# A change to a kernel

A Trainium2 kernel in Tile. Each change is traced through the code before it is run; then its result is given, and at the end why.

## The inputs

From the reference program:

~~~python
D_MODEL = 1024
BATCH = 1
SEQ = 512
DEPTH = 1
DEC_BATCH = 1
DEC_SEQ = 32
PAST_LEN = 256
CHUNK = 64
N_META = 16
Q_BLOCK = 128
EPS = 1e-6
GLA_HEADS = 4
GLA_DK = 64
GLA_DV = 128
GLA_RANK = 16
GLA_TAU = 16.0
GLA_QK = GLA_HEADS * GLA_DK
GLA_V = GLA_HEADS * GLA_DV
FOX_HEADS = 8
FOX_DH = 64
FOX_W = FOX_HEADS * FOX_DH
FORGET_BIAS_INIT = 4.0
D_FF = 4 * D_MODEL
SPLIT_SIZES = (GLA_QK, GLA_QK, GLA_V, GLA_V, GLA_RANK, FOX_W, FOX_W, FOX_W, FOX_HEADS, D_MODEL, D_MODEL)
D_IN = GLA_QK + GLA_QK + GLA_V + GLA_V + GLA_RANK + FOX_W + FOX_W + FOX_W + FOX_HEADS + D_MODEL + D_MODEL
NEG = -1e30
kernel_name = 'hybrid_gla_fox_stream_step'
_drawn_inputs = setup_inputs
def setup_inputs(seed: int = 0) -> dict:
    key = jax.random.key(seed)
    ks = jax.random.split(key, 24)
    f32 = jnp.float32
    nrm = lambda k, shape, scale: jax.random.normal(k, shape, f32) * scale
    return {
        'x_prompt': nrm(ks[0], (BATCH, SEQ, D_MODEL), 1.0),
        'x_sample': nrm(ks[1], (DEC_BATCH, DEC_SEQ, D_MODEL), 1.0),
        'cache_fox_k': nrm(ks[2], (DEPTH, DEC_BATCH, FOX_HEADS, PAST_LEN, FOX_DH), 1.0),
        'cache_fox_v': nrm(ks[3], (DEPTH, DEC_BATCH, FOX_HEADS, PAST_LEN, FOX_DH), 1.0),
        'cache_fox_logf': jax.nn.log_sigmoid(FORGET_BIAS_INIT + nrm(ks[4], (DEPTH, DEC_BATCH, FOX_HEADS, PAST_LEN), 1.0)),
        'state_gla': nrm(ks[5], (DEPTH, DEC_BATCH, GLA_HEADS, GLA_DK, GLA_DV), 1.0),
        'meta_tokens': nrm(ks[6], (N_META, D_MODEL), 1.0),
        'norm_mix': 1.0 + nrm(ks[7], (DEPTH, D_MODEL), 0.05),
        'w_in': nrm(ks[8], (DEPTH, D_MODEL, D_IN), D_MODEL ** -0.5),
        'w_gla_gate': nrm(ks[9], (DEPTH, GLA_RANK, GLA_QK), GLA_RANK ** -0.5),
        'b_gla_gate': nrm(ks[10], (DEPTH, GLA_QK), 0.01),
        'g_gla_norm': 1.0 + nrm(ks[11], (DEPTH, GLA_DV), 0.05),
        'b_fox_forget': FORGET_BIAS_INIT + nrm(ks[12], (DEPTH, FOX_HEADS), 0.1),
        'w_branch_gla': nrm(ks[13], (DEPTH, GLA_V, D_MODEL), GLA_V ** -0.5),
        'w_branch_fox': nrm(ks[14], (DEPTH, FOX_W, D_MODEL), FOX_W ** -0.5),
        'w_out': nrm(ks[15], (DEPTH, D_MODEL, D_MODEL), D_MODEL ** -0.5),
        'norm_ffn': 1.0 + nrm(ks[16], (DEPTH, D_MODEL), 0.05),
        'w_up': nrm(ks[17], (DEPTH, D_MODEL, D_FF), D_MODEL ** -0.5),
        'w_down': nrm(ks[18], (DEPTH, D_FF, D_MODEL), D_FF ** -0.5),
        'norm_final': 1.0 + nrm(ks[19], (D_MODEL,), 0.05),
    }
def setup_inputs(seed=0):
    import zlib
    import numpy as np
    out = dict(_drawn_inputs(seed))
    spreads = {}
    factors = {'cache_fox_logf': 5.376, 'b_gla_gate': 8.0, 'g_gla_norm': 3.152}
    for name, (base, spread) in spreads.items():
        noise = np.random.default_rng([zlib.crc32(name.encode()), seed]).standard_normal(out[name].shape)
        drawn = base * np.exp(spread * noise) if base else spread * noise
        out[name] = __import__('jax').numpy.asarray(drawn.astype(out[name].dtype))
    for name, factor in factors.items():
        out[name] = (out[name] * factor).astype(out[name].dtype)
    return out
~~~

## The kernel

This version passes the check below. Parts that the changes do not touch are left out, as marked.

~~~python
from contextlib import ExitStack
import concourse.bass as bass
import concourse.tile as tile
from concourse import mybir
from concourse.masks import make_identity
from concourse._compat import with_exitstack
F32 = mybir.dt.float32
F32R = mybir.dt.float32r
BF16 = mybir.dt.bfloat16
I32 = mybir.dt.int32
AF = mybir.ActivationFunctionType
ALU = mybir.AluOpType
P = 128
D = 1024
KD = D // P
# ... lines 16 to 19 left out
H = 8
# ... lines 21 to 23 left out
EPS = 1e-6
BIG = 1e30
TOK = 576
M0 = 32
TM = TOK - M0
CUT = 320
OC = [(0, CUT - M0), (CUT - M0, TM)]
TT = [(0, 64)] + [(64 + P * i, P) for i in range(4)]
NTT = len(TT)
GQ, GK, GV, GR, GLR, FQ, FK, FV, FF, GA, GB = 0, 256, 512, 1024, 1536, 1552, 2064, 2576, 3088, 3096, 4120
KP = META
PTW = 1664
@with_exitstack
def tile_hybrid_step(
    ctx: ExitStack,
    tc: tile.TileContext,
    x_prompt, x_sample, cache_k, cache_v, cache_logf, state_gla, meta_tokens,
    norm_mix, w_in, w_gate, b_gate, g_gla, b_fox, w_bgla, w_bfox, w_out,
    norm_ffn, w_up, w_down, norm_final,
    o_yp, o_ys, o_kp, o_vp, o_lp, o_sp, o_ks, o_vs, o_ls, o_ss,
):
    nc = tc.nc
    TE, ACT, DVE, POOL, SP = nc.tensor, nc.scalar, nc.vector, nc.gpsimd, nc.sync
    cpool = ctx.enter_context(tc.tile_pool(name="cpool", bufs=1))
    spool = ctx.enter_context(tc.tile_pool(name="spool", bufs=12))
    wpool = ctx.enter_context(tc.tile_pool(name="wpool", bufs=2))
    tpool = ctx.enter_context(tc.tile_pool(name="tpool", bufs=1))
# ... lines 51 to 63 stand in the diff
    BUFS = {"blk": 12, "v": 10, "tmp": 8, "yf": 8, "t2": 4}
    def blk(shape, dtype, name, tag="blk"):
        bp = {"blk": bpool, "v": vpool, "tmp": tpool, "yf": rpool, "t2": rpool}[tag]
        return bp.tile([P] + list(shape), dtype, tag=tag, name=name, bufs=BUFS[tag])
    def tmp(shape, name, dtype=F32):
        return blk(shape, dtype, name, "tmp")
    def small(shape, name, dtype=F32):
        return spool.tile([P] + list(shape), dtype, tag="sml", name=name)
    def psm(name):
        return ps_mm.tile([P, 512], F32, tag="mm", name=name)
    def psa(name):
        return ps_aux.tile([P, 512], F32, tag="aux", name=name)
    def psv(name):
        return ps_s.tile([P, 512], F32, tag="pv", name=name)
    def pss(name):
        return ps_s.tile([P, 512], F32, tag="s", name=name, bufs=2)
    turn = [0]
    def psany(name):
        turn[0] += 1
        return (psm, psa, psm, psv, psm, psa, pss, pss)[turn[0] % 8](name)
# ... lines 84 to 87 left out
    def mm(out, lhsT, rhs, start, stop):
        return TE.matmul(out, lhsT, rhs, start=start, stop=stop, skip_group_check=True)
    def split_hi(out, in_):
        ACT.activation(out, in_, AF.Copy)
    def split_lo(out, in_, hi, eng=None):
        (eng or DVE).tensor_tensor(out, in_, hi.bitcast(F32), ALU.subtract)
    GAP_RB, GAP_GATE, GAP_DECAY, GAP_STATE, GAP_OUT, GAP_HEAD, GAP_LEAD = 8, 7, 4, 16, 12, 8, 18
    ident = cpool.tile([P, P], F32, name="ident")
    make_identity(nc, ident)
# ... lines 97 to 99 left out
    wg = tmp([256], "wg")[0:17]
# ... lines 101 to 104 left out
    xs = [wpool.tile([P, D], F32, tag="raw", name="x_t0", bufs=3)]
    SP.dma_start(xs[0][32:64, :], x_sample[0])
    for a in (0, META):
        SP.dma_start(xs[0][a: a + META, :], meta_tokens)
    g1raw = [sbpool.tile([P, 4, 280], F32, tag="sb", name=f"g1raw{u}") for u in range(2)]
    def load_g1(u):
        for (eng, dst, src, n) in ((SP, 0, GK, 256), (SP, 256, FF, 8), (SP, 264, GLR, 16)):
            eng.dma_start(
                g1raw[u][:, :, dst: dst + n],
                w_in[0, 4 * u * P: 4 * (u + 1) * P, src: src + n].rearrange("(k p) n -> p k n", p=P),
            )
    for t in range(1, NTT):
        xt = ppool.tile([P, D], F32, tag="pt", name=f"x_t{t}")
        SP.dma_start(xt, x_prompt[0, P * (t - 1): P * t, :])
        xs.append(xt)
# ... lines 120 to 122 left out
    warm = tmp([512], "warm", BF16)
    DVE.memset(warm, 0.0)
    pw = psm("ps_warm")
    for _ in range(6):
        mm(pw, warm[:, 0:P], warm, True, True)
    ident_b = cq.tile([P, P], BF16, name="ident_b")
    POOL.tensor_copy(ident_b, ident)
    mask_b = cq.tile([P, P], BF16, name="mask_b")
    POOL.memset(mask_b, 0.0)
    POOL.affine_select(out=mask_b, in_=mask_b, pattern=[[-1, P]], compare_op=ALU.is_ge,
                       fill=BIG, base=0, channel_multiplier=1)
    rep_b = cq.tile([32, 4, 32], BF16, name="rep_b")
    for a in range(4):
        POOL.tensor_copy(rep_b[:, a, :], ident[0:32, 0:32])
    ones_dv = cq.tile([P, P], F32R, name="ones_dv")
    cmat = cq.tile([P, 220], F32R, name="cmat")
    cm = tmp([220], "cm")
# ... lines 140 to 142 left out
    POOL.affine_select(out=sufP, in_=sufP, pattern=[[-1, P]], compare_op=ALU.is_ge,
                       fill=0.0, base=-1, channel_multiplier=1)
# ... lines 145 to 147 left out
    POOL.affine_select(out=sufM[0:32, :], in_=sufM[0:32, :], pattern=[[0, 64]], compare_op=ALU.is_ge,
                       fill=0.0, base=META - 1, channel_multiplier=-1)
# ... lines 150 to 153 left out
    POOL.affine_select(out=indM[0:32, :], in_=indM[0:32, :], pattern=[[0, 2]], compare_op=ALU.is_ge,
                       fill=0.0, base=META - 1, channel_multiplier=-1)
    ones = cq.tile([P, P], F32, name="ones")
    POOL.memset(ones, 1.0)
    ones_d = cpool.tile([P, P], F32, name="ones_d")
    POOL.memset(ones_d, 1.0 / D)
    cdv = tmp([P], "cdv")
    POOL.memset(cdv, 1.0 / P)
    onerow = tmp([SEQ], "onerow")[0:H]
    POOL.memset(onerow, 1.0)
    eps_t = cpool.tile([P, 1], F32, name="eps_t")
    POOL.memset(eps_t, EPS)
# ... lines 166 to 170 left out
    def drain(steps):
        for _ in steps:
            pass
    def go(steps, n):
        for _ in range(n):
            next(steps, None)
# ... lines 177 to 179 left out
    def add_unit(key, parts):
        units.append((key, parts))
    loads = {}
    def unit_load(n):
        raw = loads[n] = wpool.tile([P, KD, P], F32, tag="raw", name=f"wr_{n}", bufs=3)
        k = 0
        for src in units[n][1]:
            kk = src.shape[0] // P
            SP.dma_start(raw[:, k: k + kk, :], src.rearrange("(k p) n -> p k n", p=P))
            k += kk
    def unit_prep(n):
        key, parts = units[n]
        if n not in loads:
            unit_load(n)
        raw = loads.pop(n)
        if parts[0].shape[0] == D and key[0] in IN_KEYS:
            POOL.tensor_tensor(raw, raw, gmix.unsqueeze(2).to_broadcast([P, KD, P]), ALU.mult)
        hi = wpool.tile([P, KD, P], F32R, tag="whi", name=f"wh_{n}", bufs=2)
        lo = wpool.tile([P, KD, P], F32R, tag="wlo", name=f"wl_{n}", bufs=2)
        split_hi(hi, raw)
        split_lo(lo, raw, hi)
        done[key] = (hi, lo)
    nxt = [0]
    def use(key, ahead=1):
        idx = [u[0] for u in units].index(key)
        while nxt[0] < len(units) and nxt[0] <= idx + ahead:
            unit_prep(nxt[0])
            nxt[0] += 1
        return done.pop(key)
    pairw = {}
# ... lines 210 to 219 stand in the diff
                              for c in range(2) for k in range(2)]
        for dst, src in ((u1[:, 0], a11), (u1[:, 1], a22), (u21[:, 0], a21), (u12[:, 0], a12)):
            SP.dma_start(dst, src.rearrange("(k p) n -> p k n", p=P))
        yield
        W = pairs[g] = {}
# ... lines 225 to 233 stand in the diff
            split_lo(l_, src, h_)
            for m, nm in enumerate(names):
                W[nm] = (h_[:, m], l_[:, m])
        s31 = t(pairw["R"], "s31", 2, F32)
        DVE.tensor_tensor(s31, u1, u21.to_broadcast([P, 2, K4, P]), ALU.add)
        yield
        s24 = t(pairw["R"], "s24", 2, F32)
        DVE.tensor_tensor(s24[:, 0], s31[:, 1], u1[:, 0], ALU.add)
# ... lines 242 to 265 stand in the diff
        yield
    def down_prep(c, d):
        n = 2 * len(CHUNKS[c])
        r0 = 256 * CHUNKS[c][0]
        final = c == NCH - 1
        if final:
            raw = wpool.tile([P, n, P], F32, tag="raw", name=f"dr{c}_{d}", bufs=3)
        else:
            raw = blk([n, P], F32, f"dr{c}_{d}", "v")
        SP.dma_start(raw, w_down[0, r0: r0 + P * n, P * d: P * d + P].rearrange("(k p) n -> p k n", p=P))
        yield
        if not final:
            pl, tag, bufs = [pairw["L"]] * 2, "dh dl".split(), 2
        elif d < 2:
            pl, tag, bufs = [wpool] * 2, "whi wlo".split(), 2
        else:
            pl, tag, bufs = [late["yp"]] * 2, "lh ll".split(), KD - 2
        hi, lo = [pl[i].tile([P, n, P], F32R, tag=tag[i], name=f"{tag[i]}{c}_{d}", bufs=bufs) for i in range(2)]
        split_hi(hi, raw)
        split_lo(lo, raw, hi)
        downs[c, d] = (hi, lo)
# ... lines 287 to 297 left out
    TAIL += [(g, d) for d in range(4, KD) for g in ("ga", "gb")]
# ... lines 299 to 302 left out
    for d in range(KD):
        add_unit(("br", d), [w_bgla[0, :, P * d: P * d + P], w_bfox[0, :, P * d: P * d + P]])
    WO_ORDER = (0, 4, 1, 5, 2, 6, 3, 7)
    for d in WO_ORDER:
        add_unit(("wo", d), wcols(w_out, P * d))
    xh = xpool.tile([P, KD, TOK], F32R, tag="x", name="xh")
    xl = xpool.tile([P, KD, TOK], F32R, tag="x", name="xl")
    pp = psa("ps_prm")
    TE.transpose(pp[:, 0:8], prm[0:8, :], ident[0:8, 0:8])
# ... lines 312 to 315 left out
    def late_params():
        pp = psa("ps_prm2")
        TE.transpose(pp[:, 0:9], prm2[0:9, :], ident[0:9, 0:9])
        DVE.tensor_copy(prmT, pp[:, 0:9])
    ss = cpool.tile([P, NTT], F32, name="ss")
    POOL.memset(ss, 0.0)
    g1h, g1l = [], []
    def prep_g1(k):
        if k % 2 == 0:
            g1h.append(blk([2, 280], F32R, f"g1h{k}", "yf"))
            g1l.append(blk([2, 280], F32R, f"g1l{k}", "yf"))
        h_, l_, raw = g1h[k // 2][:, k % 2, :], g1l[k // 2][:, k % 2, :], g1raw[k // 4][:, k % 4, :]
        ACT.activation(h_, raw, AF.Copy, scale=gmix[:, k: k + 1])
        DVE.scalar_tensor_tensor(l_, raw, gmix[:, k: k + 1], h_.bitcast(F32), ALU.mult, ALU.subtract)
    x2 = [tmp([4, P], f"x2_{i}", F32R) for i in range(2)]
    def prep_x(t):
        c0, n = TT[t]
        for hf in range(2):
            ps = psm(f"ps_x{t}_{hf}")
            pv = ps[:, : 4 * n].rearrange("p (k c) -> p k c", k=4)
            for j in range(4):
                k = 4 * hf + j
                TE.transpose(pv[:, j, :], xs[t][:n, P * k: P * k + P], ident[:n, :n])
            dh, dl = [x[:, 4 * hf: 4 * hf + 4, c0: c0 + n] for x in (xh, xl)]
# ... lines 340 to 347 left out
    def sum_squares(t):
        n = TT[t][1]
        junk = tmp([D], f"sqj{t}", BF16)
        if t in (2, 4):
            ACT.activation(junk[:n], xs[t][:n], AF.Square, accum_out=ss[:n, t: t + 1])
        else:
            DVE.tensor_tensor_reduce(junk[:n], xs[t][:n], xs[t][:n], 1.0, 0.0, ALU.mult, ALU.add, ss[:n, t: t + 1])
    def newton(out, y, ms, n, w, name):
# ... lines 356 to 358 left out
        DVE.scalar_tensor_tensor(out, a[:n], 1.5, y[:n], ALU.add, ALU.mult)
    def rsqrt(out, sumsq, n, w, name):
        ms = small([w], name + "_ms")
        DVE.tensor_scalar(ms[:n], sumsq, 1.0 / D, EPS, ALU.mult, ALU.add)
# ... lines 363 to 366 left out
    r = cpool.tile([P, NTT], F32, name="r")
    def token_tile(wh, wl, N, t, ps, kstep=KD):
        c0, n = TT[t]
        i = 0
        if t == 0:
            for b, k in [(b, k) for k0 in range(0, KD, kstep) for b in (wh, wl) for k in range(k0, k0 + kstep)]:
                mm(ps[:, :N], x2[k // 4][:, k % 4, :], b(k), i == 0, i == 2 * KD - 1)
# ... lines 374 to 376 left out
        for a, b, k in [(a, b, k) for k0 in range(0, KD, kstep) for a, b in ((xh, wh), (xl, wh), (xh, wl))
                        for k in range(k0, k0 + kstep)]:
            mm(ps[:n, :N], a[:, k, c0: c0 + n], b(k), i == 0, i == 3 * KD - 1)
            i += 1
            yield
    def evac_tok(dst, t, n, ps, N):
        if t == 0:
            half = tmp([SEQ], "half")
            ACT.activation(half[:n, :N], ps[n: 2 * n, :N], AF.Copy)
            DVE.tensor_tensor(half[:n, :N], ps[:n, :N], half[:n, :N], ALU.add)
            ACT.activation(dst, half[:n, :N], AF.Copy, scale=r[:n, t: t + 1])
        else:
            ACT.activation(dst, ps[:n, :N], AF.Copy, scale=r[:n, t: t + 1])
    def token_major(wh, wl, N, evac, name, order=range(NTT)):
        for t in order:
            n = TT[t][1]
            ps = psm(f"ps_{name}{t}")
            yield from token_tile(wh, wl, N, t, ps)
            evac(t, n, ps)
    g1t = ppool.tile([P, NTT, 284], F32, tag="pt", name="g1t")
    g1 = [g1t[:, t, :] for t in range(NTT)]
    POOL.memset(g1t[:, :, 280:281], 1.0)
    fall = cq.tile([P, NTT, H], F32, name="fall")
    POOL.memset(fall, 0.0)
    def evac_g1(t, n, ps):
        g = g1[t]
        evac_tok(g[:n, 0:280], t, n, ps, 280)
        POOL.tensor_tensor(fall[:n, t, :], g[:n, 256:264], bfb[:n, :], ALU.add)
# ... lines 405 to 407 left out
    for k in range(4, KD):
        prep_g1(k)
    g1ps = []
    for t in range(NTT):
        if t + 1 < NTT:
            prep_x(t + 1)
        g1ps.append((psa, psv, psa, pss, pss)[t](f"ps_g1{t}"))
        drain(token_tile(lambda k: g1h[k // 2][:, k % 2, :], lambda k: g1l[k // 2][:, k % 2, :], 280, t, g1ps[t], 4))
    for t in range(NTT):
        sum_squares(t)
    rsqrt(r, ss, P, NTT, "r1")
# ... lines 419 to 423 left out
    for t, (c0, n) in enumerate(TT):
        evac_g1(t, n, g1ps[t])
    def prep512(col, name, tags):
        hs, ls = [], []
        for u in range(4):
            raw = wpool.tile([P, 2, 512], F32, tag="raw", name=f"{name}raw{u}", bufs=3)
            SP.dma_start(raw, w_in[0, 2 * u * P: 2 * (u + 1) * P, col: col + 512].rearrange("(k p) n -> p k n", p=P))
            for j in range(2):
                h_ = blk([512], F32R, f"{name}h{2 * u + j}", tags[0])
                l_ = blk([512], F32R, f"{name}l{2 * u + j}", tags[1])
                g_ = gmix[:, 2 * u + j: 2 * u + j + 1]
                ACT.activation(h_, raw[:, j, :], AF.Copy, scale=g_)
                DVE.scalar_tensor_tensor(l_, raw[:, j, :], g_, h_.bitcast(F32), ALU.mult, ALU.subtract)
                hs.append(h_)
                ls.append(l_)
        return (lambda k: hs[k]), (lambda k: ls[k])
    gvh, gvl = prep512(GV, "gv", ("blk", "v"))
    gvt = [ppool.tile([P, 3, 512], F32, tag="pt", name=f"gvt{i}") for i in range(2)]
    gv = [gvt[t // 3][:, t % 3, :] for t in range(NTT)]
# ... lines 443 to 445 left out
    go(gv_steps, GAP_RB)
    rb = cq.tile([P, TOK], F32, name="rb")
    for t0, t1 in ((0, 3), (3, 5)):
        a, b = TT[t0][0], TT[t1 - 1][0] + P
        psr = pss(f"ps_rb{t0}")
        for t in range(t0, t1):
            c0, n = TT[t]
            if t % 4 == 0:
                dgs = tmp([4, P], f"dg{t}")
            dg = dgs[:, t % 4, :]
            DVE.tensor_scalar(dg[:n, :n], ident[:n, :n], r[:n, t: t + 1], None, ALU.mult)
            mm(psr[:, c0 - a: c0 - a + n], ones[:n, :], dg[:n, :n], True, True)
        ACT.activation(rb[:, a:b], psr[:, 0: b - a], AF.Copy)
    la_h = sbpool.tile([P, NTT, 256], F32R, tag="sb", name="la_h")
    la_l = sbpool.tile([P, NTT, 256], F32R, tag="sb", name="la_l")
    def gla_gate_steps(t):
        c0, n = TT[t]
        pt = psa(f"ps_glr{t}")
        TE.transpose(pt[:17, :n], g1[t][:n, 264:281], ident[:n, :n])
        gT = tmp([P], f"glrT{t}", F32R)
# ... lines 466 to 471 left out
        mm(pz[:n, 0:256], gT[0:81, :n], wgs, True, True)
        e1 = tmp([256], f"e1_{t}")
# ... lines 474 to 480 left out
    gg = [gla_gate_steps(t) for t in range(NTT)]
    for i in range(NTT + 2):
        for t in (i, i - 2):
            if 0 <= t < NTT:
                next(gg[t])
                go(gv_steps, GAP_GATE)
    def blocks_steps(key, ks, wh, wl, ah, al, spans, evac, psf, both=False):
        last = ks[-1]
        pss_ = [psf(f"ps_{key}_{ci}") for ci in range(len(spans))] if both else None
        todo = [(ci, part) for part in (0, 1) for ci in range(len(spans))] if both else \
               [(ci, part) for ci in range(len(spans)) for part in (0, 1)]
        for ci, part in todo:
            a, b = spans[ci]
            if not both and part == 0:
                ps = psf(f"ps_{key}_{ci}")
            if both:
                ps = pss_[ci]
            i = 0
            for w_, x_ in ((wh, ah), (wl, ah), (wh, al)):
                for k in ks:
                    if (k == last) == bool(part):
                        mm(ps[:, : b - a], w_[:, k, :], x_(k, a, b), part == 0 and i == 0, part == 1 and i == 2)
# ... lines 503 to 506 left out
    def blocks(*args, **kw):
        drain(blocks_steps(*args, **kw))
# ... lines 509 to 513 left out
        yield from blocks_steps("_".join(map(str, key)), range(KD), wh, wl, xhs, xls, spans, evac, psf)
    def proj(*args, **kw):
        drain(proj_steps(*args, **kw))
    pg = psv("ps_gt")
    def totals(t):
        c0, n = TT[t]
# ... lines 520 to 527 left out
    def decays(t):
        c0, n = TT[t]
# ... lines 530 to 537 left out
    def chunk_states(t):
        c0, n = TT[t]
# ... lines 540 to 546 left out
        for c in range(2):
            ch = 2 * t + c
            dst = sblk[ch // 6][:, ch % 6]
# ... lines 550 to 567 left out
    drain(gv_steps)
# ... lines 569 to 592 left out
    for t, (c0, n) in enumerate(TT):
        pl = psl[0][:H, 0:64] if t == 0 else psl[1][:H, c0 - 64: c0 - 64 + n]
# ... lines 595 to 614 left out
    def evac_fv(t, n, ps):
# ... lines 616 to 629 left out
        for g in range(2):
            src = v[:, 256 * g: 256 * g + 256].rearrange("t (h d) -> t h d", h=4)
# ... lines 632 to 655 left out
        def evac_gq(ci, a, b, ps, qa=qa, qb=qb, qs=qs):
# ... lines 657 to 674 left out
    drain(gq[0])
    drain(gq[1])
# ... lines 677 to 680 left out
    def gla_out_steps(name, w, pv, products, dsts):
# ... lines 682 to 685 left out
        sq = tmp([512], "gsq_" + name)
# ... lines 687 to 696 left out
        for dst, view in dsts:
# ... lines 698 to 714 left out
    drain(fv_steps)
# ... lines 716 to 718 left out
    def proj_fk(p):
# ... lines 720 to 731 left out
        for hh in range(2):
            own, oth = slice(64 * hh, 64 * hh + 64), slice(64 - 64 * hh, 128 - 64 * hh)
# ... lines 734 to 765 left out
    def proj_fq(p):
# ... lines 767 to 773 left out
        for hh in range(2):
            own, oth = slice(64 * hh, 64 * hh + 64), slice(64 - 64 * hh, 128 - 64 * hh)
# ... lines 776 to 787 left out
        exps.append(ACT.activation(sb, sb, AF.Exp, bias=m, scale=-1.0, accum_out=rs).ins)
# ... lines 789 to 797 left out
        for tl, src in ((ck, cache_k), (cv, cache_v)):
# ... lines 799 to 805 left out
    def sample_scores(g):
# ... lines 807 to 815 left out
        ps = psv(f"ps_sS{g}")
        for a in range(4):
# ... lines 818 to 820 left out
            mm(ps[32 * a: 32 * a + 32, 0:PAST], q_, kTs[b0: b0 + 64, a // 2, :], True, True)
            mm(ps[32 * a: 32 * a + 32, PAST: PAST + SMP], q_, kS[b0: b0 + 64, h // 2, :], True, False)
        mm(ps[:, PAST: PAST + SMP], rep_b.rearrange("p a b -> p (a b)"), mask_b[0:32, 0:32], False, True)
        sb = tmp([PAST + SMP], f"sbS{g}")
        softmax(sb, score_min(sb, 0, ps[:, 0: PAST + SMP], cb, 3.0e38, f"S{g}"), f"S{g}")
        sgs[g] = (sb, cv)
    def sample_values(g):
        sb, cv = sgs.pop(g)
        pt = psa(f"ps_ptS{g}")
        TE.transpose(pt[:, 0:P], sb[:, 0:P], ident)
        TE.transpose(pt[:, P: 2 * P], sb[:, P: 2 * P], ident)
        TE.transpose(pt[:, 2 * P: 3 * P], sb[:, 160:288], ident)
        pts = tmp([3, P], f"pts{g}")
        ACT.activation(pts, pt[:, 0:384].rearrange("p (a b) -> p a b", a=3), AF.Copy)
        yield
        for a in range(2):
# ... lines 837 to 840 left out
            for kt in range(2):
                mm(pv[:, 0:64], cv[:, kt, P * a: P * a + P], pts[:, kt, 64 * a: 64 * a + 64], kt == 0, False)
            mm(pv[:, 0:64], fvs0[0][:, P * p: P * p + P], pts[:, 2, 64 * a: 64 * a + 64], False, True)
# ... lines 844 to 852 left out
    def head_scores(h):
        p = h // 2
        cb = tmp([META + SEQ], f"cb{h}")
        SP.dma_start(cb, cPd[h].partition_broadcast(P))
        sbt = sbs[h] = sbpool.tile([P, SBO[4]], F32, tag="sb", name=f"sb{h}")
        for i in range(4):
# ... lines 859 to 863 left out
            for a, b in ([(0, w)] if i < 3 else [(0, 400), (400, 528)]):
                ps = pss(f"ps_s{h}_{i}_{a}")
                mm(ps[:, 0: b - a], q_, kh[:, a:b], True, False)
                mm(ps[:, 0: b - a], q_, kl[:, a:b], False, b < w)
                if b == w:
                    mm(ps[:, b - a - P: b - a], ident_b, mask_b, False, True)
                m = score_min(sb, a, ps[:, 0: b - a], cb, m, f"{h}_{i}_{a}")
                if b == w:
                    softmax(sb, m, f"{h}_{i}")
                yield
    def head_values(h):
        p, b0 = h // 2, 64 * (h % 2)
        ptm = ptm2[0]
        sbt = sbs.pop(h)
        pm = psa(f"ps_ptm{h}")
        for i in range(4):
            TE.transpose(pm[:, P * i: P * i + P], sbt[:, SBO[i]: SBO[i] + P], ident)
# ... lines 881 to 885 left out
        for i in range(4):
            pt = psa(f"ps_pt{h}_{i}")
            o = SBO[i] + META
            for j in range(i + 1):
                TE.transpose(pt[:, P * j: P * j + P], sbt[:, o + P * j: o + P * j + P], ident)
            src = pt[:, : P * (i + 1)].rearrange("p (j q) -> p j q", q=P)
            js = slice(i, 4 * i + 1, 3)
            dh, dl = [tl.rearrange("p (b q) -> p b q", q=P)[:, js, :] for tl in (pth, ptl)]
            ACT.activation(dh, src, AF.Copy)
            DVE.tensor_tensor(dl, src, dh.bitcast(F32), ALU.subtract)
            yield
        g, hh = h // 4, h % 4
        po = psv(f"ps_pv{h}")
        mm(po, V[0][g][:, hh, :], ptm, True, False)
        for j in range(4):
            a = 512 * j
            mm(po[:, P * j:], V[j + 1][g][:, hh, :], pth[:, a: a + SEQ - P * j], False, False)
        for j in range(4):
            a = 512 * j
            mm(po[:, P * j:], V[j + 1][g][:, hh, :], ptl[:, a: a + SEQ - P * j], False, j == 3)
        if p not in yfs:
            new_yfs(p)
        lo_ = tmp([SEQ], f"pvt{h}")
        ACT.activation(lo_[0:64, :], po[64:128, :], AF.Copy)
        DVE.tensor_tensor(yfs[p][b0: b0 + 64, SMP:], po[0:64, :], lo_[0:64, :], ALU.add)
        yield
    yfh, yfl = [None] * 4, [None] * 4
    def pair_out(p):
        yfh[p] = blk([TM], F32R, f"yfh{p}", "yf")
        yfl[p] = blk([TM], F32R, f"yfl{p}", "yf")
# ... lines 916 to 918 left out
    def gate_steps(key):
        t = blk([TM], F32, f"{key[0]}{key[1]}", "v" if key[0] != "gr" and key[1] >= 4 else "blk")
        def evac(ci, a, b, ps):
            DVE.tensor_tensor(t[:, a - M0: b - M0], ps, rb[:, a:b], ALU.mult)
        yield from proj_steps(key, evac)
        gates[key] = t
    def fill_steps():
        for key in FILL:
            if key[0] == "fk":
                yield from proj_fk(key[1])
            elif key[0] == "fq":
                yield from proj_fq(key[1])
                ready.add(key[1])
# ... lines 932 to 937 left out
    def fill(n):
        for _ in range(n):
            next(filler, None)
    def attend():
# ... lines 942 to 945 left out
        for h in range(H + 2):
# ... lines 947 to 952 left out
            elif h in (4, 7):
                X = [sv_[h // 5]] * 3
            for i in range(5):
                order += S[i: i + 1]
                if i == 0 and h > 1:
                    order.append(va[h - 2])
                    if h in (5, 9):
                        order.append((h - 3) // 2)
                order += T[i: i + 1]
                order += X[i: i + 1]
            if h in (4, 7):
                order.append((h - 3) // 2)
# ... lines 965 to 979 left out
    def sigmoid(out, in_):
        sigs.append(ACT.activation(out, in_, AF.Sigmoid).ins)
        after(sigs[-1], exps[-6:])
    ygh, ygl = [], []
    for hh in range(GH):
        drain(gate_steps(("gr", hh)))
        gr = gates.pop(("gr", hh))
        sg = tmp([TM], f"sgr{hh}")
# ... lines 988 to 990 left out
        yh, yl = blk([TM], F32R, f"ygh{hh}", "t2"), blk([TM], F32R, f"ygl{hh}", "tmp")
        split_hi(yh, gr)
        split_lo(yl, gr, yh)
        ygh.append(yh)
        ygl.append(yl)
    for key in TAIL[GH:]:
        drain(gate_steps(key))
    mh, ml = [], []
    for d in range(KD):
        sa, sb_ = gates.pop(("ga", d)), gates.pop(("gb", d))
# ... lines 1001 to 1003 left out
        def evac_a(ci, a, b, ps, sa=sa):
            DVE.tensor_tensor(sa[:, a:b], ps, sa[:, a:b], ALU.mult)
        def evac_b(ci, a, b, ps, sb_=sb_):
            DVE.tensor_tensor(sb_[:, a:b], ps, sb_[:, a:b], ALU.mult)
        blocks(f"ya{d}", range(4), wh, wl, lambda k, a, b: ygh[k][:, a:b], lambda k, a, b: ygl[k][:, a:b],
               OC, evac_a, psany)
        blocks(f"yb{d}", range(4, 8), wh, wl, lambda k, a, b: yfh[k - 4][:, a:b], lambda k, a, b: yfl[k - 4][:, a:b],
               OC, evac_b, psany)
        POOL.tensor_tensor(sa, sa, sb_, ALU.add)
        h_, l_ = [blk([TM], F32R, f"m{x}{d}", "blk" if d < 6 else "v") for x in "hl"]
        split_hi(h_, sa)
        split_lo(l_, sa, h_)
        mh.append(h_)
        ml.append(l_)
    mixR.close()
# ... lines 1019 to 1022 left out
    HT = TM // 2
    B11, BM, B21, B22, BT4, BN, BT3 = range(7)
    ffnR = ExitStack()
    hpool = pool(ffnR, "hpool", 4, "right")
    pairw["R"] = pool(ffnR, "wxr", 1, "right")
    hH = [hpool.tile([P, 7, HT], F32R, tag="hh", name=f"hh{j}") for j in range(4)]
    hL = [hpool.tile([P, 7, HT], F32R, tag="hl", name=f"hl{j}") for j in range(4)]
    hs = [None] * KD
    def halves(v):
        return v.rearrange("p (s t) -> p s t", s=2)
    def half_pair(name):
        return pairw["R"].tile([P, 2, HT], F32, tag="ur", name=name, bufs=4)
    def operands(d, late=False):
        j, g = d % 4, gffn[:, d: d + 1]
        H_, L_ = hH[j], hL[j]
        def hi(i, src):
            split_hi(H_[:, i: i + src.shape[1], :], src)
        def lo(i, src):
            split_lo(L_[:, i: i + src.shape[1], :], src, H_[:, i: i + src.shape[1], :])
        if d < 4:
            ba, bb = bts[0] = half_pair(f"ba{j}"), half_pair(f"bb{j}")
            ACT.activation(ba[:, 0, :], hs[d][:, 0:HT], AF.Copy, scale=g)
            ACT.activation(bb[:, 1, :], hs[d][:, HT:], AF.Copy, scale=g)
            DVE.tensor_tensor(ba[:, 1, :], ba[:, 0, :], bb[:, 1, :], ALU.subtract)
            hi(B11, ba)
            lo(B11, ba)
            return
        ba, bb = bts[0]
        b2 = half_pair(f"b2{j}")
# ... lines 1052 to 1096 stand in the diff
    late = {}
    def alloc_ytok():
        ffnR.close()
        yp = pool(ctx, "ypool", 1, "right")
        late["gfin"] = yp.tile([P, D], F32, name="gfin")
        POOL.dma_start(late["gfin"], norm_final.partition_broadcast(P))
# ... lines 1103 to 1118 stand in the diff
            junk = late["yp"].tile([P, 512], F32, tag="fj", name=f"fj{g}_{t}", bufs=2)
            ACT.activation(junk[:n, :w], ps[:n, :w], AF.Square, accum_out=s3[:n, t, g: g + 1])
            DVE.tensor_tensor(ytok[t][:n, P * d0: P * d1], ps[:n, :w], late["gfin"][:n, P * d0: P * d1], ALU.mult)
    s3b = cpool.tile([P, NTT], F32, name="s3b")
    def final_early(t0, t1):
        DVE.tensor_tensor(s3b[:, t0:t1], s3[:, t0:t1, 0], s3[:, t0:t1, 1], ALU.add)
        DVE.tensor_scalar(s3b[:, t0:t1], s3b[:, t0:t1], 1.0 / D, EPS, ALU.mult, ALU.add)
    def final_norm(t0, t1):
        w = t1 - t0
        y, ms, r3 = [small([w], f"r3{x}_{t0}") for x in ("y", "ms", "r")]
        for t in range(t0, t1):
            ACT.activation(y[:, t - t0: t - t0 + 1], s3[:, t, 2:3], AF.Ln, scale=1.0 / D, bias=s3b[:, t: t + 1])
        DVE.scalar_tensor_tensor(ms, s3[:, t0:t1, 2], 1.0 / D, s3b[:, t0:t1], ALU.mult, ALU.add)
        ACT.activation(y, y, AF.Exp, scale=-0.5)
        newton(r3, y, ms, P, w, f"r3{t0}")
        for t in range(t0, t1):
            n = OT[t][1]
            yt = ytok[t]
            sc = r3[:n, t - t0: t - t0 + 1]
            c1 = 600
# ... lines 1139 to 1145 stand in the diff
        for j in range(4):
# ... lines 1147 to 1183 stand in the diff
        go(prep, 1)
# ... lines 1185 to 1191 stand in the diff
        yield
        Y = psm(f"ps_y{g}")
        yv = Y[:, :HT]
        product(Y, W["a12"], B21, True)
        go(prep, 1)
        DVE.tensor_tensor(fa[:, 0, :], yv, fa[:, 0, :], ALU.add)
# ... lines 1198 to 1203 stand in the diff
        ACT.activation(fb[:, 0, :], xv, AF.Copy)
        DVE.scalar_tensor_tensor(fb, fb, 0.0, fb, ALU.min, ALU.mult)
        def rest():
            split_hi(uh[:, 2:4, :], fb)
            split_lo(ul[:, 2:4, :], fb, uh[:, 2:4, :])
        tail.append(rest)
        yield
    us = {}
    dn = [(c, d) for c in range(NCH) for d in range(KD)]
    dpreps = {}
    def dstart(i):
        if i < len(dn):
            dpreps[i] = down_prep(*dn[i])
            go(dpreps[i], 1)
    def u_tile(c, k):
        return [u[:, 2 * (k % 2): 2 * (k % 2) + 2, :].rearrange("p s t -> p (s t)") for u in us[CHUNKS[c][k // 2]]]
    def down(i):
        c, d = dn[i]
        if i + 1 < 8 * (NCH - 1):
            go(dpreps[i + 1], 1)
        dstart(i + 2)
        wh, wl = downs.pop((c, d))
        psf = (psa, pss)[d % 2]
        pd = [psf(f"ps_dn{c}_{d}_{ci}") for ci in range(2)]
        K = 2 * len(CHUNKS[c])
        old, new = range(K - 2), range(K - 2, K)
        for ci, ks in (((0, old), (1, old), (0, new), (1, new)) if d == 0 else ((0, range(K)), (1, range(K)))):
            a, b = OC[ci]
            for k in ks:
                uh, ul = u_tile(c, k)
                for m, (w_, x_) in enumerate(((wh, uh), (wl, uh), (wh, ul))):
                    mm(pd[ci][:, : b - a], w_[:, k, :], x_[:, a:b], k == 0 and m == 0, k == K - 1 and m == 2)
        for ci in range(2):
            evac_down(c, d, ci, pd[ci])
    def evac_down(c, d, ci, ps):
        a, b = OC[ci]
        w = b - a
        if c == 0:
            if ci == 0:
                acc[d] = blk([TM], F32, f"acc{d}", "v")
            ACT.activation(acc[d][:, a:b], ps[:, :w], AF.Copy)
# ... lines 1245 to 1265 stand in the diff
    dstart(1)
# ... lines 1267 to 1280 stand in the diff
    while tail:
# ... lines 1282 to 1287 stand in the diff
        wh, wl = downs[c, d]
        for k in ks:
            uh, ul = u_tile(c, k)
            for m, (w_, x_) in enumerate(((wh, uh), (wl, uh), (wh, ul))):
                mm(ps[:, : b - a], w_[:, k, :], x_[:, a:b], k == 0 and m == 0, k == K - 1 and m == 2)
    def last_ps(d, ci):
# ... lines 1294 to 1309 stand in the diff
    prep_last(2)
    for d in range(KD):
        if d < 2:
            ps = first[d]
            last(d, 0, ps, range(K - 2, K))
        else:
            ps = last_ps(d, 0)
            last(d, 0, ps, range(K))
        rest_a = last_evac(d, 0, ps)
        prep_last(d + 3)
        if 4 <= d < 7:
            final_part(0, [d - 4])
    for d in range(KD):
        ps = last_ps(d, 1)
        if d < KD - 1:
            last(d, 1, ps, range(K))
        else:
# ... lines 1327 to 1336 stand in the diff
            final_part(0, T1)
# ... lines 1338 to 1343 stand in the diff
        'norm_mix', 'w_in', 'w_gla_gate', 'b_gla_gate', 'g_gla_norm', 'b_fox_forget', 'w_branch_gla',
        'w_branch_fox', 'w_out', 'norm_ffn', 'w_up', 'w_down', 'norm_final']
_OUTS = [((1, 512, 1024), 'float32'), ((1, 32, 1024), 'float32'), ((1, 1, 8, 528, 64), 'float32'),
         ((1, 1, 8, 528, 64), 'float32'), ((1, 1, 8, 528), 'float32'), ((1, 1, 4, 64, 128), 'float32'),
         ((1, 1, 8, 32, 64), 'float32'), ((1, 1, 8, 32, 64), 'float32'), ((1, 1, 8, 32), 'float32'),
         ((1, 1, 4, 64, 128), 'float32')]
def kernel(**inputs):
    import numpy as _np
    import concourse.bacc as _bacc
    import concourse.tile as _tile
    from concourse import mybir as _mybir
    from concourse.bass_utils import run_bass_kernel_spmd as _run
    nc = _bacc.Bacc("TRN2", target_bir_lowering=False, num_devices=1)
    arrays, args = {}, []
    for name in _INS:
        a = _np.ascontiguousarray(inputs[name])
        arrays[f"in_{name}_dram"] = a
        args.append(nc.dram_tensor(f"in_{name}_dram", a.shape, _mybir.dt.from_np(a.dtype), kind="ExternalInput").ap())
    for i, (shape, dtype) in enumerate(_OUTS):
        dt = _mybir.dt.from_np(_np.dtype(dtype))
        args.append(nc.dram_tensor(f"out_{i}_dram", shape, dt, kind="ExternalOutput").ap())
# ... lines 1365 to 1368 left out
~~~

## The check

Each version is built for the chip and then run in the instruction-level simulator with its race detector on. The run must end, and the outputs must be finite and agree with the reference within bounds. A version can fail by a data race, a semaphore race, a deadlock, NaN or inf, wrong values, a read of memory that it has not written, or a refusal by the build. The simulator fills memory that was never written with NaN and refuses most reads of bytes that still belong to an earlier tile. Tile gives a tile its slot at its first write; tiles of one tag take their slots in the order in which the code first writes them, while other ready work may be reordered; a deadlock over slots is found when the kernel is built.

## Change 1, to the kernel above

~~~diff
--- before.py
+++ after.py
@@ -51,13 +51,13 @@
     vpool = ctx.enter_context(tc.tile_pool(name="vpool", bufs=1))
     def pool(stack, name, bufs, side):
         return stack.enter_context(tc.tile_pool(name=name, bufs=bufs, side=side, reuse_waits="tile"))
-    mixR, mixL = ExitStack(), ExitStack()
+    mixR, mixL, mixX = ExitStack(), ExitStack(), ExitStack()
     cq = pool(mixR, "cq", 1, "right")
     rpool = pool(mixR, "rpool", 1, "right")
     ppool = pool(mixR, "ppool", 4, "right")
     sbpool = pool(mixR, "sbpool", 2, "right")
-    xpool = pool(mixL, "xpool", 2, "left")
     bpool = pool(mixL, "bpool", 1, "left")
+    xpool = pool(mixX, "xpool", 2, "left")
     ps_mm = ctx.enter_context(tc.tile_pool(name="ps_mm", bufs=3, space=bass.MemoryType.PSUM))
     ps_aux = ctx.enter_context(tc.tile_pool(name="ps_aux", bufs=2, space=bass.MemoryType.PSUM))
     ps_s = ctx.enter_context(tc.tile_pool(name="ps_s", bufs=1, space=bass.MemoryType.PSUM))
@@ -210,10 +210,14 @@
     pairs = {}
     K4 = KD // 2
     def pair_prep(g):
-        u1 = wpool.tile([P, 2, K4, P], F32, tag="raw", name=f"wr1_{g}", bufs=3)
+        if g == 0:
+            u = pairw["Z"].tile([P, 4, K4, P], F32, tag="u0", name="u0", bufs=1)
+            u1, u21, u12 = u[:, 0:2], u[:, 2:3], u[:, 3:4]
+        else:
+            u1 = wpool.tile([P, 2, K4, P], F32, tag="raw", name=f"wr1_{g}", bufs=3)
         if g == 1:
             u21, u12 = [blk([1, K4, P], F32, f"wr2{x}_{g}", "v") for x in "ab"]
-        else:
+        elif g > 1:
             u2 = wpool.tile([P, 2, K4, P], F32, tag="raw", name=f"wr2_{g}", bufs=3)
             u21, u12 = u2[:, 0:1], u2[:, 1:2]
         a11, a12, a21, a22 = [w_up[0, 512 * k: 512 * k + 512, P * (2 * g + c): P * (2 * g + c) + P]
@@ -225,9 +229,8 @@
         def t(pl, tag, m=2, dtype=F32R, bufs=1):
             return pl.tile([P, m, K4, P], dtype, tag=tag, name=f"{tag}_{g}", bufs=bufs)
         def one(nm):
-            if g == 0 and nm in ("s2", "s3", "s4"):
-                return [blk([1, K4, P], F32R, f"{nm}{x}_{g}", "v") for x in "hl"]
-            return t(pairw["L"], nm + "h", 1), t(pairw["L"], nm + "l", 1)
+            pl = pairw["Z"] if g == 0 else pairw["L"]
+            return t(pl, nm + "h", 1), t(pl, nm + "l", 1)
         def split(tiles, i, names, src):
             h_, l_ = [x[:, i: i + len(names)] for x in tiles]
             split_hi(h_, src)
@@ -242,24 +245,21 @@
         if g == 0:
             DVE.tensor_tensor(s24[:, 1], s24[:, 0], u12[:, 0], ALU.add)
             yield
+            for nm, src in (("a11", u1[:, 0:1]), ("s1", s31[:, 1:2]), ("s2", s24[:, 0:1]), ("s4", s24[:, 1:2]),
+                            ("s3", s31[:, 0:1]), ("a12", u12), ("a22", u1[:, 1:2])):
+                split(one(nm), 0, [nm], src)
+                yield
+            return
         A = t(wpool, "whi", bufs=2), t(wpool, "wlo", bufs=2)
         split(A, 0, ["a11"], u1[:, 0:1])
         yield
-        if g > 0:
-            DVE.tensor_tensor(s24[:, 1], s24[:, 0], u12[:, 0], ALU.add)
+        DVE.tensor_tensor(s24[:, 1], s24[:, 0], u12[:, 0], ALU.add)
         split(A, 1, ["s1"], s31[:, 1:2])
         yield
-        if g == 0:
-            split(one("s2"), 0, ["s2"], s24[:, 0:1])
-            yield
-            split(one("s4"), 0, ["s4"], s24[:, 1:2])
-        else:
-            B = t(wpool, "whi", bufs=2), t(wpool, "wlo", bufs=2)
-            split(B, 0, ["s2", "s4"], s24)
+        B = t(wpool, "whi", bufs=2), t(wpool, "wlo", bufs=2)
+        split(B, 0, ["s2", "s4"], s24)
         yield
         split(one("s3"), 0, ["s3"], s31[:, 0:1])
-        if g == 0:
-            yield
         split(one("a12"), 0, ["a12"], u12)
         yield
         split(one("a22"), 0, ["a22"], u1[:, 1:2])
@@ -1052,45 +1052,50 @@
         ACT.activation(b2, halves(hs[d]), AF.Copy, scale=g)
         DVE.scalar_tensor_tensor(bb[:, 0, :], ba[:, 1, :], -1.0, b2[:, 1, :], ALU.mult, ALU.subtract)
         DVE.tensor_tensor(bb[:, 1, :], b2[:, 1, :], bb[:, 1, :], ALU.subtract)
-        hi(BN, bb)
-        lo(BN, bb)
-        def rest():
+        def part1():
+            hi(BN, bb)
+            lo(BN, bb)
+        def part2():
             hi(B21, b2)
             lo(B21, b2)
+        def part3():
             DVE.scalar_tensor_tensor(ba[:, 0, :], bb[:, 0, :], -1.0, b2[:, 0, :], ALU.mult, ALU.subtract)
             hi(BT4, ba[:, 0:1, :])
             lo(BT4, ba[:, 0:1, :])
         if late:
-            tail.append(rest)
+            slots.extend((part1, part2, part3))
         else:
-            rest()
+            for p_ in (part1, part2, part3):
+                p_()
     bts = [None]
     tail = []
+    slots = []
+    xres = {}
+    for d in WO_ORDER:
+        xres[d] = tmp([TM], f"xres{d}")
+        POOL.tensor_tensor(xres[d], xh[:, d, M0:].bitcast(F32), xl[:, d, M0:].bitcast(F32), ALU.add)
+    mixX.close()
+    pairw["Z"] = pool(mixL, "wz", 1, "left")
+    prep = pair_prep(0)
     for n, d in enumerate(WO_ORDER):
-        xr = tmp([TM], f"xres{d}")
-        POOL.tensor_tensor(xr, xh[:, d, M0:].bitcast(F32), xl[:, d, M0:].bitcast(F32), ALU.add)
+        xr = xres[d]
         wh, wl = use(("wo", d))
-        if n == KD - 3:
-            unit_load(nxt[0])
-            prep = pair_prep(0)
-            go(prep, 1)
-        if n == KD - 2:
-            go(prep, 2)
-        if n == KD - 1:
-            go(prep, 3)
+        go(prep, {1: 1, 2: 2, 4: 4, 6: 3}.get(n, 0))
         def evac_o(ci, a, b, ps, xr=xr):
             DVE.tensor_tensor(xr[:, a:b], ps, xr[:, a:b], ALU.add)
         blocks(f"wo{d}", range(KD), wh, wl, lambda k, a, b: mh[k][:, a:b], lambda k, a, b: ml[k][:, a:b],
                OC, evac_o, psany, both=n == 0)
         hs[d] = xr
         operands(d, n == KD - 1)
-    mixL.close()
     ffnL = ctx.enter_context(ExitStack())
-    pairw["L"] = pool(ffnL, "wxl", 1, "left")
-    upool = pool(ffnL, "upool", 4, "left")
-    fpool = pool(ffnL, "fpool", 1, "left")
+    ffn = {}
+    def ffn_pools():
+        mixL.close()
+        pairw["L"] = pool(ffnL, "wxl", 1, "left")
+        ffn["u"] = pool(ffnL, "upool", 4, "left")
+        ffn["f"] = pool(ffnL, "fpool", 1, "left")
+        ffn["r2"] = ffn["f"].tile([P, TM], F32, name="r2")
     acc = [None] * KD
-    r2 = fpool.tile([P, TM], F32, name="r2")
     OT = [(0, SMP)] + [(SMP + P * i, P) for i in range(4)]
     s3 = cpool.tile([P, NTT, 3], F32, name="s3")
     ytok = []
@@ -1103,16 +1108,20 @@
         late["yp"] = yp
         ytok.extend(yp.tile([P, D], F32, name=f"ytok{t}") for t in range(NTT))
     GRP = [(0, 4), (4, 7), (7, 8)]
+    lastps = {}
+    def final_first(tiles):
+        for t in tiles:
+            c0, n = OT[t]
+            lastps[t] = ps = (psm, psv, psm, psv, psm)[t](f"ps_fin2_{t}")
+            mm(ps[:n, 0:P], hs[KD - 1][:, c0: c0 + n], ident, True, False)
     def final_part(g, tiles, rest=None):
         d0, d1 = GRP[g]
         w = P * (d1 - d0)
         for t in tiles:
             c0, n = OT[t]
-            ps = (psm, psv, psm, psm)[t % 4](f"ps_fin{g}_{t}")
+            ps = lastps[t] if rest is not None else (psm, psv, psm, psm)[t % 4](f"ps_fin{g}_{t}")
             if rest is not None:
-                tl, a = rest
-                mm(ps[:n, 0:P], hs[d0][:, c0: c0 + n], ident, True, False)
-                mm(ps[:n, 0:P], tl[:, c0 - a: c0 - a + n], ident, False, True)
+                mm(ps[:n, 0:P], rest[t], ident, False, True)
             else:
                 for d in range(d0, d1):
                     TE.transpose(ps[:n, P * (d - d0): P * (d - d0) + P], hs[d][:, c0: c0 + n], ident)
@@ -1139,7 +1148,7 @@
             DVE.tensor_scalar(yt[:n, 0:c1], yt[:n, 0:c1], sc, None, ALU.mult)
             ACT.activation(yt[:n, c1:], yt[:n, c1:], AF.Copy, scale=sc)
             dst = o_ys[0] if t == 0 else o_yp[0, P * (t - 1): P * t, :]
-            SP.dma_start(dst, yt[:n])
+            (ACT if t == NTT - 1 else SP).dma_start(dst, yt[:n])
     POOL.memset(s3, 0.0)
     def product(ps, w, b, start):
         n = 0
@@ -1147,37 +1156,32 @@
             for w_, x_ in ((0, hH), (1, hH), (0, hL)):
                 mm(ps[:, :HT], w[w_][:, j, :], x_[j][:, b, :], start and n == 0, n == 11)
                 n += 1
+    def more():
+        if slots:
+            slots.pop(0)()
     def up_pair(g):
         nonlocal prep
         W = pairs.pop(g)
-        uh = upool.tile([P, 4, HT], F32R, tag="uh", name=f"uh{g}")
-        ul = upool.tile([P, 4, HT], F32R, tag="ul", name=f"ul{g}")
-        us[g] = (uh, ul)
-        fa, fb = half_pair(f"fa{g}"), half_pair(f"fb{g}")
+        fa = half_pair(f"fa{g}")
+        fb = half_pair(f"fb{g}") if g else blk([2, HT], F32, "fb0", "v")
         X, V = psm(f"ps_x{g}"), psm(f"ps_v{g}")
         xv, vv = X[:, :HT], V[:, :HT]
         product(X, W["a11"], B11, True)
         ACT.activation(fa[:, 0, :], xv, AF.Copy)
         while tail:
             tail.pop(0)()
-        if g == 0:
-            own, prep = prep, pair_prep(1)
-            go(prep, 1)
-            go(own, 1)
-        else:
-            drain(prep)
-            prep = pair_prep(g + 1) if g < 15 else iter(())
-            go(prep, 1)
+        more()
+        drain(prep)
+        prep = pair_prep(g + 1) if g < 15 else iter(())
+        go(prep, 1)
         yield
         product(V, W["s1"], BM, True)
         ACT.activation(fb[:, 1, :], vv, AF.Copy)
-        if g == 0:
-            go(own, 1)
+        more()
         yield
         product(X, W["s2"], BN, False)
         ACT.activation(fa[:, 1, :], xv, AF.Copy)
-        if g == 0:
-            drain(own)
+        more()
         go(prep, 1)
         yield
         product(V, W["s4"], B22, False)
@@ -1185,7 +1189,10 @@
         DVE.tensor_tensor(fa[:, 1, :], vv, fa[:, 1, :], ALU.add)
         yield
         product(X, W["s3"], BT3, False)
-        x3 = fpool.tile([P, HT], F32, tag="x3", name=f"x3_{g}", bufs=1)
+        if g == 0:
+            x3 = blk([HT], F32, "x3_0", "v")
+        else:
+            x3 = ffn["f"].tile([P, HT], F32, tag="x3", name=f"x3_{g}", bufs=1)
         go(prep, 1)
         ACT.activation(x3, xv, AF.Copy)
         DVE.tensor_tensor(fb[:, 1, :], x3, fb[:, 1, :], ALU.add)
@@ -1198,6 +1205,11 @@
         DVE.scalar_tensor_tensor(fa, fa, 0.0, fa, ALU.max, ALU.mult)
         yield
         product(X, W["a22"], BT4, False)
+        if g == 0:
+            ffn_pools()
+        uh = ffn["u"].tile([P, 4, HT], F32R, tag="uh", name=f"uh{g}")
+        ul = ffn["u"].tile([P, 4, HT], F32R, tag="ul", name=f"ul{g}")
+        us[g] = (uh, ul)
         go(prep, 1)
         split_hi(uh[:, 0:2, :], fa)
         split_lo(ul[:, 0:2, :], fa, uh[:, 0:2, :])
@@ -1245,21 +1257,21 @@
         elif c < NCH - 1:
             DVE.tensor_tensor(acc[d][:, a:b], ps[:, :w], acc[d][:, a:b], ALU.add)
             if c == NCH - 2:
-                DVE.tensor_tensor(acc[d][:, a:b], acc[d][:, a:b], r2[:, a:b], ALU.mult)
+                DVE.tensor_tensor(acc[d][:, a:b], acc[d][:, a:b], ffn["r2"][:, a:b], ALU.mult)
                 DVE.tensor_tensor(hs[d][:, a:b], acc[d][:, a:b], hs[d][:, a:b], ALU.add)
     def square(d):
         if d == 0:
-            ACT.activation(r2, hs[d], AF.Square)
+            ACT.activation(ffn["r2"], hs[d], AF.Square)
         else:
-            sq = fpool.tile([P, TM], F32, tag="dt", name=f"sq{d}", bufs=2)
+            sq = ffn["f"].tile([P, TM], F32, tag="dt", name=f"sq{d}", bufs=2)
             ACT.activation(sq, hs[d], AF.Square)
-            DVE.tensor_tensor(r2, r2, sq, ALU.add)
-    def norm2():
-        for a, b in OC:
+            DVE.tensor_tensor(ffn["r2"], ffn["r2"], sq, ALU.add)
+    def norm2(ci):
+        for a, b in OC[ci: ci + 1]:
             ps = psv(f"ps_r2_{a}")
-            mm(ps[:, : b - a], ones_d, r2[:, a:b], True, True)
-            DVE.tensor_scalar(r2[:, a:b], ps[:, : b - a], EPS, None, ALU.add)
-            DVE.reciprocal(r2[:, a:b], r2[:, a:b])
+            mm(ps[:, : b - a], ones_d, ffn["r2"][:, a:b], True, True)
+            DVE.tensor_scalar(ffn["r2"][:, a:b], ps[:, : b - a], EPS, None, ALU.add)
+            DVE.reciprocal(ffn["r2"][:, a:b], ffn["r2"][:, a:b])
     REGULAR = [{1: (0,), 3: (1,), 5: (2,), 6: (3,)}, {1: (4,), 3: (5,), 5: (6,), 6: (7,)}]
     EARLY = [{3: (0,), 5: (1,), 6: (2,)}, {1: (3,), 2: (4,), 3: (5,), 5: (6,), 6: (7,)}]
     dstart(0)
@@ -1267,14 +1279,14 @@
     for c in range(NCH):
         for jj, g in enumerate(CHUNKS[c]):
             for n, _ in enumerate(up_pair(g)):
-                if c == 0 and n == 5:
+                if c == 0 and n == 6:
                     go(dpreps[0], 1)
                 for d in (EARLY if c == 1 else REGULAR)[jj].get(n, ()) if 0 < c and jj < 2 else ():
                     down(8 * (c - 1) + d)
                     if c == 1:
                         square(d)
-                    if c == 3 and d == 2:
-                        norm2()
+                    if c == 3 and 2 <= d < 4:
+                        norm2(d - 2)
                 if jj == 2 and n in (2, 4):
                     go(dpreps[8 * c + n // 2 - 1], 1)
                     dstart(8 * c + n // 2 + 1)
@@ -1282,6 +1294,7 @@
         tail.pop(0)()
     alloc_ytok()
     c = NCH - 1
+    T0, T1 = range(3), range(3, NTT)
     K = 2 * len(CHUNKS[c])
     def last(d, ci, ps, ks):
         a, b = OC[ci]
@@ -1294,16 +1307,22 @@
         return (psa, pss)[d % 2](f"ps_dn{c}_{d}_{ci}")
     def last_evac(d, ci, ps):
         a, b = OC[ci]
-        dt_ = fpool.tile([P, TM], F32, tag="dt", name=f"dt{c}_{d}_{ci}", bufs=2)
-        DVE.tensor_tensor(dt_[:, : b - a], ps[:, : b - a], r2[:, a:b], ALU.mult)
         if d < KD - 1:
+            dt_ = ffn["f"].tile([P, TM], F32, tag="dt", name=f"dt{c}_{d}_{ci}", bufs=2)
+            DVE.tensor_tensor(dt_[:, : b - a], ps[:, : b - a], ffn["r2"][:, a:b], ALU.mult)
             DVE.tensor_tensor(hs[d][:, a:b], hs[d][:, a:b], dt_[:, : b - a], ALU.add)
-        return dt_, a
+            return
+        dt_ = ffn["f"].tile([P, TM], F32, tag="dt", name=f"dt{c}_{d}_{ci}", bufs=2)
+        out = {}
+        for t in (T0, T1)[ci]:
+            c0, n = OT[t]
+            out[t] = dt_[:, c0 - a: c0 - a + n]
+            DVE.tensor_tensor(out[t], ps[:, c0 - a: c0 - a + n], ffn["r2"][:, c0: c0 + n], ALU.mult)
+        return out
     def prep_last(d):
         if d < KD:
             go(dpreps[8 * c + d], 1)
             dstart(8 * c + d + 2)
-    T0, T1 = range(3), range(3, NTT)
     first = [last_ps(d, 0) for d in range(2)]
     for d in range(2):
         last(d, 0, first[d], range(K - 2))
@@ -1327,10 +1346,11 @@
             last(d, 1, ps, range(3))
             final_part(1, T1)
             last(d, 1, ps, range(3, K))
-            final_early(3, NTT)
+            final_first(T1)
         if d == 0:
             final_part(1, T0)
         if d == 1:
+            final_first(T0)
             final_part(2, T0, rest_a)
             final_early(0, 3)
         if d == 5:
@@ -1338,6 +1358,7 @@
         rest = last_evac(d, 1, ps)
         if d == 2:
             final_norm(0, 3)
+    final_early(3, NTT)
     final_part(2, T1, rest)
     final_norm(3, NTT)
 _INS = ['x_prompt', 'x_sample', 'cache_fox_k', 'cache_fox_v', 'cache_fox_logf', 'state_gla', 'meta_tokens',
~~~

### Trace

1. Hunks in order.
- Pools: new stack `mixX` holds `xpool`, now opened after `bpool` on the left.
- `pair_prep`: pair 0 loads into `u0` (pool `wz`) and splits seven weights into single-slot `wz` tags; "raw", "whi", "wlo" and "v" are no longer used for it.
- `operands`: the late work becomes `part1..3` in `slots`.
- wo loop: eight `xres` tiles ("tmp") are written first, `mixX.close()`, `wz` opens, new `go` counts, `unit_load(nxt[0])` removed.
- `ffn_pools()`: `mixL.close()`, `wxl`, `upool`, `fpool`, `r2` move into `up_pair(0)`.
- `final_first`/`lastps`: the last PSUM group is split in two.
- Last output DMA issued from ACT.
- `up_pair`: `more()`, `fb0` and `x3_0` on "v", `uh`/`ul` made late.
- `norm2(ci)`; `dpreps[0]` advanced at n == 6.
- `last_evac` returns a dict; `final_early(3, NTT)` moves after the loop.

2. Left pools. Order is `bpool`, `xpool`; `xpool` closes first, `wz` opens above `bpool`, and `mixL` closes both. `xh`+`xl` = 2 × 8 × 576 × 4 = 36,864 B. `wz`: `u0` 4 × 4 × 128 × 4 = 8,192 B, plus 14 tiles × 2,048 = 28,672 B, total 36,864 B. It fits the freed space exactly. The last printed reads of `xh`/`xl` are the `xres` adds, before the close.

3. "tmp" slots: 8. At the `xres` loop `ygl0..3` are last read in `blocks(f"ya{d}")` at d = 7, whose matmuls need no `xres`. All eight `xres` stay live as `hs`, which equals `BUFS["tmp"]`. No later `tmp` call is printed. No cycle.

4. Steps of `pair_prep(0)`, by `next`: 1 DMA; 2 `s31`; 3 `s24[:, 0]`, `s24[:, 1]` (one more if a yield sits in unprinted lines 242 to 244); then seven splits. The loop gives 1+2+4+3 = 10 calls: all seven splits, or six. `product(X, W["a11"], ...)` finds `a11`, split at n = 4. `W` is the same dict, and `drain(prep)` completes it before `s1`…`a22` are looked up. `s31`/`s24` (pool `wxr`) of pair 1 are written after that drain.

5. Removed `unit_load(nxt[0])` at n = 5: `unit_prep` has `if n not in loads: unit_load(n)`. "whi"/"wlo" now see only wo units, two live with `ahead=1`. Pair 1 takes A at step 4 and B at step 6, after all wo matmuls.

6. Is `pairw["L"]` used before `ffn_pools()`? In `up_pair(0)` prep(1) is advanced: after drain (1, DMA), at n = 2 (2, `s31`); the printed `go`s at `s3`, the context line after hunk 1185 and `a12`, plus possibly one after `s4`, bring it to at most step 6 (B, `wpool`). Step 7 (`one("s3")`, pool L) comes with the `go` after `ffn_pools()`. If an extra yield exists the count only lags. `dpreps[0]` uses `pairw["L"]` in its second step; the yields are n = 0 (a11), 1 (s1), 2 (s2), 3 (s4), 4 (s3), 5 (a12), 6 (end), so n == 6 falls after `ffn_pools()`. `ffn["u"]`, `ffn["f"]`, `ffn["r2"]` are first touched at or after it.

7. Late parts for d = 7 (j = 3, last in `WO_ORDER`). `part1` writes BN, BT3 after the a11 product; first read is `product(X, W["s2"], BN)`. `part2` writes B21, B22 after s1; read at s4 and a12. `part3` writes BT4 after s2; read at a22. B11 and BM come from d = 3. Each write precedes its read.

8. Tag "ur", 4 slots. At `up_pair(0)`: `ba3`, `bb3`, `b23` are live until `part3`; `fa0` takes the fourth, whose last holder's readers ran at n = 5. `fb0` sits on "v". For pair 1, `fa1`, `fb1` reuse slots freed by `part3`, beside `fa0`. Four suffice.

9. Tag "v", 10 slots. During wo: `mh6, ml6, mh7, ml7`, and `dr0_0`, `dr0_1` after it. Then `u21`, `u12` of pair 1, `fb0`, `x3_0`: ten at most, and the four `m` tiles free after wo7. Is there a later squeeze? `fb0` is released by `rest()` in `up_pair(1)`, long before eight `acc` tiles and two `dr` tiles fill the tag. `dr0_0` waits for its split until n = 6, holding one slot without blocking anyone.

10. `mixL.close()` with `wz` tiles: `a22` is read by the product traced just before it. `uh0`, `dh`, and pair 1's `s3h` reuse `bpool`/`wz` bytes under `reuse_waits="tile"`; their waits are on wo and pair 0 matmuls, which do not depend on them. `fb0`, `x3_0`, `fa` are in pools that stay open.

11. `norm2`: c = 3, d = 2 handles OC[0] = (0, 288), d = 3 handles (288, 544). `r2` is complete after `square(7)` in c = 1. Its first multiplying read is `evac_down` for `c == NCH - 2`, called as `down(8*(c-1)+d)` in loop c = NCH−1. `CHUNKS` is left out; the old single call at c = 3, d = 2 would already be too late for d = 0, 1 if NCH were 4, so NCH ≥ 5 and both halves precede the reads.

12. Final PSUM. `OT` = (0,32), (32,128), (160,128), (288,128), (416,128); T0 lies in OC[0], T1 in OC[1]. `out[3]` = `dt_[:, 0:128]`, `out[4]` = `dt_[:, 128:256]`; T0 gives columns 0:32, 32:160, 160:288. At d = 1: `final_first(T0)` takes mm, pv, mm, each start=True, and `final_part(2, T0, rest_a)` adds with start=False at once. At d = 7: `lastps[3]` is pv (1 slot), `lastps[4]` is mm; no `psm`/`psv` call lies between it and `final_part(2, T1, rest)`. The Trainium skill, "PSUM — Partial Sum Buffer", says a first matmul clears written-bits only in its own bank; `last` uses psa/pss banks, so the open groups survive. `hs[7]` got its residual in `evac_down` and is not updated by `last_evac` for d = 7.

13. "dt", 2 slots. `rest_a` (d = 7, ci = 0) holds one; ci = 1, d = 0 takes the other; `final_part(2, T0)` at d = 1 precedes that trip's `last_evac`. Free in time.

14. `final_early(3, 5)` reads `s3[:, 3:5, 0]` (d = 5) and `[.., 1]` (`final_part(1, T1)`, d = 7) and precedes `final_norm(3, 5)`. The ACT DMA is a plain fp32 copy, which the Trainium skill, "DMA: Bandwidth & Descriptors", allows from ACT; it reads `ytok[4]` after both scalings under tile dependencies.

15. Space on the right and in the FFN pools: the same tags and sizes; `wz` is closed before `wxl`, `upool`, `fpool` open.

16. No fault follows from the printed lines. The riskiest new access is `one("s3")` of pair 1 and `dpreps[0]` reaching `pairw["L"]`, closed by `if g == 0: ffn_pools()` ahead of the last `go(prep, 1)` and by `n == 6`; the count of `go` calls in unprinted lines leaves small doubt. The version is expected to pass.

Verdict before the run: it passes the check (chance of passing: 80 in 100).

### Result

The version passed the check. It also gave the right result on a Trainium2 chip.

## Why change 1 passed

A near version deadlocked:

~~~text
DeadlockException: Deadlock detected!
Tile wr1_3_5659 (needed by I-5661, InstDMACopy from kernel.py::226) is waiting for a slot of tag 'raw' of pool 'wpool' (bufs=3); all of that tag's slots are held by wr1_1_5283, wr1_2_5444, wr2_2_5445.
Tile fb0_5265 (needed by I-5302, InstActivation from kernel.py::1178) is waiting for a slot of tag 'ur' of pool 'wxr' (bufs=4); all of that tag's slots are held by b23_5253, ba3_5194, bb3_5195, fa0_5264.
If the tiles on a line above must be live at the same time, raise bufs= for their tag or give some of them another tag.
  line 1385, in kernel: with _tile.TileContext(nc) as tc:
~~~

From that version to this one:

~~~diff
--- before.py
+++ after.py
@@ -1163,5 +1163,6 @@
         nonlocal prep
         W = pairs.pop(g)
-        fa, fb = half_pair(f"fa{g}"), half_pair(f"fb{g}")
+        fa = half_pair(f"fa{g}")
+        fb = half_pair(f"fb{g}") if g else blk([2, HT], F32, "fb0", "v")
         X, V = psm(f"ps_x{g}"), psm(f"ps_v{g}")
         xv, vv = X[:, :HT], V[:, :HT]
~~~

The tightest place is tag "ur" of pool `wxr`, `bufs=4`. The change spreads the late work of `operands(7)` over three `more()` calls, so `ba3`, `bb3` and `b23` stay live until `part3`, traced after the `s2` product. `fa0` takes the fourth slot. `fb` is first written earlier, by `ACT.activation(fb[:, 1, :], vv, AF.Copy)` after the `s1` product. The line `fb = half_pair(f"fb{g}") if g else blk([2, HT], F32, "fb0", "v")` moves that fifth tile to "v" (10 slots).

The near version lacks it. Its message names `fb0` waiting for "ur", held by `b23`, `ba3`, `bb3` and `fa0`. The rule comes from the message and the check: a tile needs a free slot of its tag at its first write, and these holders' last readers are traced after that write. Likely `hi(B21, b2)` stood behind the blocked copy on ACT, with `lo(B21, b2)` and `part3` behind it on DVE; the message does not name these. The `wr1_3` wait on "raw" is likely a consequence. The build gave no program, so nothing reached a chip.

The kernel before the change had the same `fa, fb = half_pair(...), half_pair(...)` line. There `rest()` ran whole in `while tail:`, before the first write of `fb`, and freed the three slots.

The trace in hindsight. Step 8 decided it: four "ur" holders, `fb0` on "v".

False:
- Step 4, "unprinted lines 242 to 244": they are printed; the 10 calls give exactly seven splits.
- Step 5, "A at step 4 and B at step 6": steps 3 and 5.
- Step 6, "possibly one after `s4`": that `go` is printed. Five calls precede `ffn_pools()` and reach B; "Step 7 (`one("s3")`" is step 6, the sixth call. The order holds with no margin.
- Step 16, "`go` calls in unprinted lines": all six are printed.

Step 11 inferred `NCH` with `CHUNKS` left out; the pass settles that `r2` is ready in time.

To carry over. When a change defers the last readers of tiles to later points in the code, list the live tiles of that tag at each first write in between and compare with `bufs`. A slot whose holder is last read after that write, by work that stands behind the write or depends on it, should not be counted as free.
